# A change to a kernel

A Trainium2 kernel in raw Bass. Each change is traced through the code before it is run; then its result is given, and at the end why.

## The inputs

From the reference program:

~~~python
D_MODEL = 1024
BATCH = 1
SEQ = 512
DEPTH = 1
DEC_BATCH = 8
DEC_SEQ = 1
PAST_LEN = 2048
PAGE_SIZE = 128
M_HEADS = 4
M_HEAD_DIM = 128
M_WIDTH = M_HEADS * M_HEAD_DIM
M_CONV = 4
M_CHUNK = 64
A_HEADS = 8
A_KV_HEADS = 2
A_HEAD_DIM = 64
A_WIDTH = A_HEADS * A_HEAD_DIM
A_GROUP = A_HEADS // A_KV_HEADS
A_SCALE = A_HEAD_DIM ** -0.5
CMP_STRIDE = 16
CMP_BLOCK = 2 * CMP_STRIDE
CMP_HIDDEN = A_HEAD_DIM
SEL_BLOCK = 64
N_SEL = 16
WINDOW = 512
Q_BLOCK = 128
R_HEADS = 8
R_HEAD_DIM = 64
R_WIDTH = R_HEADS * R_HEAD_DIM
R_DECAY_RANK = 64
R_A_RANK = 64
R_GATE_RANK = 128
R_COLS = 3 * R_WIDTH + R_DECAY_RANK + R_A_RANK + R_GATE_RANK
LN_X_EPS = 64e-5
D_FF = ((-(-8 * D_MODEL // 3)) + 255) // 256 * 256
IN_SPLITS = (2 * M_WIDTH, M_WIDTH, M_WIDTH, 2 * M_HEADS,
             A_WIDTH, 6 * A_KV_HEADS * A_HEAD_DIM, 3 * A_HEADS,
             R_COLS, 3 * D_MODEL)
IN_COLS = sum(IN_SPLITS)
RMS_EPS = 1e-6
NEG = -1e30
FORCE = 1e9
~~~

The reference program's inputs, by name, type and shape:

~~~text
x_prompt: float32 [1, 512, 1024]
x_sample: float32 [8, 1, 1024]
cache_cmp_k: float32 [1, 160, 128, 2, 64]
cache_cmp_v: float32 [1, 160, 128, 2, 64]
cache_slc_k: float32 [1, 160, 128, 2, 64]
cache_slc_v: float32 [1, 160, 128, 2, 64]
cache_win_k: float32 [1, 8, 512, 2, 64]
cache_win_v: float32 [1, 8, 512, 2, 64]
state_mlstm_conv: float32 [1, 8, 3, 1024]
state_mlstm_C: float32 [1, 8, 4, 128, 128]
state_mlstm_n: float32 [1, 8, 4, 128]
state_mlstm_m: float32 [1, 8, 4]
state_rwkv_shift: float32 [1, 8, 1, 1792]
state_rwkv: float32 [1, 8, 8, 64, 64]
page_table: int32 [8, 16]
norm1_g: float32 [1, 1024]
w_in: float32 [1, 1024, 8224]
mlstm_if_bias: float32 [1, 2, 4]
mlstm_conv_w: float32 [1, 4, 1024]
mlstm_conv_b: float32 [1, 1024]
nsa_cmp_pe: float32 [1, 2, 32, 64]
nsa_cmp_w1: float32 [1, 2, 2048, 64]
nsa_cmp_w2: float32 [1, 2, 64, 64]
rwkv_mu: float32 [1, 1792]
rwkv_w0: float32 [1, 512]
rwkv_w2: float32 [1, 64, 512]
rwkv_a0: float32 [1, 512]
rwkv_a2: float32 [1, 64, 512]
rwkv_g2: float32 [1, 128, 512]
rwkv_k_k: float32 [1, 512]
rwkv_k_a: float32 [1, 512]
rwkv_r_k: float32 [1, 8, 64]
rwkv_ln_g: float32 [1, 512]
rwkv_ln_b: float32 [1, 512]
w_branch_m: float32 [1, 512, 1024]
w_branch_a: float32 [1, 512, 1024]
w_branch_r: float32 [1, 512, 1024]
w_out: float32 [1, 1024, 1024]
norm2_g: float32 [1, 1024]
w_gate_up: float32 [1, 1024, 5632]
w_down: float32 [1, 2816, 1024]
final_norm_g: float32 [1024]
~~~

## The kernel

This version passes the check below. Parts that the changes do not touch are left out, as marked.

~~~python
from contextlib import ExitStack
import concourse.bass as bass
from concourse import mybir
import numpy as np
F32 = mybir.dt.float32
I32 = mybir.dt.int32
ALU = mybir.AluOpType
ACT = mybir.ActivationFunctionType
AX = mybir.AxisListType
D, T, NS = 1024, 512, 8
TOK = T + NS
HALF = TOK // 2
KT = D // 128
MH, MD = 4, 128
NPAGE, PAGE = 16, 128
NBLK = 33
FF = 2816
FT = FF // 128
RMS_EPS, LN_EPS = 1e-6, 64e-5
NEG = -1e30
RING = 4
CH = 64
NC_ = T // CH
SCALE = 64 ** -0.5
KSCALE = MD ** -0.5
N_RWKV, N_MQK, N_MV, N_MO, N_Q, N_KV = 14, 8, 4, 4, 4, 6
# ... lines 27 to 56 left out
    at, cols, out = 0, {}, []
# ... lines 58 to 62 left out
def block_selector():
    e = np.zeros((128, NPAGE, 2, 64))
    for b in range(32):
        e[b, b // 2, b % 2] = 1.0
    return e.reshape(128, 2048)[0:32].astype(np.float32)
PRM = {}
# ... lines 69 to 73 left out
NPRM = _at
class Counts:
    def __init__(self, nc, ctx, known):
        self.nc, self.ctx, self.known, self.found, self.sems, self.count = nc, ctx, known, {}, {}, {}
    def sem(self, key):
        if key not in self.sems:
            self.sems[key] = self.ctx.enter_context(self.nc.semaphore(key))
        return self.sems[key]
    def _add(self, key, name, n):
        self.count[key] = self.count.get(key, 0) + n
        if name:
            self.found[name] = (key, self.count[key])
        return self.sem(key), n
    def step(self, engine, *name):
        return self._add(engine + "_steps", name, 1)
    def tile_done(self, g):
        return self._add("tile_done", ("tile", g), 1)
    def moved(self, name, *index, lane=""):
        return self._add(f"moved_{name}{lane}", (name, *index), 16)
    def so_far(self, engine):
        return self.sem(engine + "_steps"), self.count[engine + "_steps"]
    def at(self, *name):
        key, value = self.known[name] if self.known else ("pe_steps", 1)
        return self.sem(key), value
def v3(ap, a):
    return ap.rearrange("p (a n) -> p a n", a=a)
def build(nc, io, known, phases):
    ctx = ExitStack()
    with ctx:
        counts = Counts(nc, ctx, known)
        sem, step, tile_done, moved, so_far, at = (counts.sem, counts.step, counts.tile_done, counts.moved,
                                                   counts.so_far, counts.at)
        _, CC = constants()
        NCN = max(b for _, b in CC.values())
        def sb(name, n, dt=F32):
            return ctx.enter_context(nc.sbuf_tensor(name, [128, n], dt))
        PS = ctx.enter_context(nc.psum_tensor("PS", [128, 8, 512], F32))
# ... lines 111 to 117 left out
        def C(name, a=None):
            v = cn[:, CC[name][0]:CC[name][1]]
            return v if a is None else v3(v, a)
        def col(name, i=0):
            a = PRM[name][0] + i
            return prm[:, a:a + 1]
        def region(at, n):
            return arena[:, at:at + n]
        def tiles(ap, n):
            return v3(ap, n)
        def halves(ap):
            return v3(ap, 2)
        def pair(i):
            return PS[:, 2 * i:2 * i + 2, 0:HALF]
        XN = tiles(xn[:, :], KT)
        YR = tiles(yr[:, :], 4)
        id128 = C("ident")
        PIECES = []
        start = {}
        def plan(name, sizes):
            start[name] = len(PIECES)
            PIECES.extend(sizes)
# ... lines 140 to 147 left out
        def weight(g, k):
            s = g % RING
            return ring[:, s * 1024 + k * 128:s * 1024 + (k + 1) * 128]
        def product(pe, g, bank, src, first=True, last=True, kts=8, k0=0):
            pe.wait_ge(*at("weights", g))
            for k in range(kts):
                for half in range(2):
                    ins = nc.tensor.matmul(PS[:, 2 * bank + half, 0:HALF], weight(g, k),
                                           src[:, k0 + k, half * HALF:(half + 1) * HALF],
                                           start=first and k == 0, stop=last and k == kts - 1)
            ins.then_inc(*tile_done(g))
        def meet(eng, name, phase):
            if name + "_steps" in counts.count:
                eng.wait_ge(*so_far(name))
            eng.sem_inc(sem("phase_left"), 1)
            eng.wait_ge(sem("phase_left"), 4 * (phase + 1))
        def bones(pe, src, names, which="bones"):
            for t in range(4):
                for half in range(2):
                    ins = nc.tensor.matmul(PS[:, 2 * t + half, 0:HALF], C(which), src[:, t, half * HALF:(half + 1) * HALF],
                                           start=True, stop=True)
            ins.then_inc(*step("pe", *names))
        ALL8 = PS[:, :, 0:HALF]
        def all8(ap):
            return ap.rearrange("p (t n) -> p t n", t=8)
        X0 = tiles(region(0, KT * TOK), KT)
        SQ = tiles(region(KT * TOK, KT * TOK), KT)
        def norm_pe(pe, tag, sq):
            pe.wait_ge(*at(tag, "squares"))
            for k in range(KT):
                for half in range(2):
                    ins = nc.tensor.matmul(PS[:, 6 + half, 0:HALF], C("ones"), sq[:, k, half * HALF:(half + 1) * HALF],
                                           start=k == 0, stop=k == KT - 1)
            ins.then_inc(*step("pe", tag, "sum"))
        def norm_act(act, tag):
            act.wait_ge(*at(tag, "mean"))
            nc.scalar.activation(rs[:, :], rs[:, :], ACT.Sqrt).then_inc(*step("act", tag, "root"))
            act.wait_ge(*so_far("act"))
        def norm_dve(v, tag, src, sq, dst, gain):
            nc.vector.tensor_tensor(sq, src, src, ALU.mult).then_inc(*step("dve", tag, "squares"))
            v.wait_ge(*so_far("dve"))
            v.wait_ge(*at(tag, "sum"))
            nc.vector.tensor_scalar(halves(rs[:, :]), pair(3), 1.0 / D, RMS_EPS, ALU.mult, ALU.add).then_inc(*step("dve", tag, "mean"))
            v.wait_ge(*so_far("dve"))
            v.wait_ge(*at(tag, "root"))
            nc.vector.reciprocal(rs[:, :], rs[:, :]).then_inc(*step("dve"))
            v.wait_ge(*so_far("dve"))
            for k in range(KT):
                nc.vector.scalar_tensor_tensor(dst[:, k, :], src[:, k, :], col(gain, k), rs[:, :], ALU.mult, ALU.mult).then_inc(*step("dve", tag, "out"))
            v.wait_ge(*so_far("dve"))
        class Norm1:
            def pe(pe):
                pe.wait_ge(*at("cn"))
                norm_pe(pe, "norm1", SQ)
            def act(act):
                norm_act(act, "norm1")
            def dve(v):
                v.wait_ge(*at("x"))
                v.wait_ge(*at("cn"))
                v.wait_ge(*at("prm"))
                norm_dve(v, "norm1", X0, SQ, XN, "g1")
            def pool(p):
                p.dma_start(cn[:, :], io["cn"]).then_inc(*moved("cn"))
                p.dma_start(prm[:, :], io["prm"]).then_inc(*moved("prm"))
                p.dma_start(region(0, KT * TOK), io["x"]).then_inc(*moved("x"))
        a = 0
        def take(n):
            nonlocal a
            a += n
            return region(a - n, n)
# ... lines 218 to 224 left out
        MX = tiles(mixed, 14)
        RC = tiles(raw, 14)
        shift = small_r[:, 0:112].rearrange("p (t b) -> p t b", t=14)
        WS = small_r[:, 112:144].rearrange("p (t b) -> p t b", t=4)
        GL = small_r[:, 144:176].rearrange("p (t c) -> p t c", t=4)
        R_, K_, V_ = MX[:, 0:4, :], MX[:, 4:8, :], MX[:, 8:12, :]
        LW, AA, KK, TMP, G, BN = (tiles(r, 4) for r in (LWr, AAr, KKr, TMPr, Gr, BNr))
# ... lines 232 to 234 left out
        AR = raw[:, 0:4096].rearrange("p (t c k n) -> p t c k n", t=4, c=NC_, k=2)
        BH = tiles(raw[:, 4096:6144], 4)
        KH, CUM = tiles(KHr, 4), tiles(CUMr, 4)
        CUMc = CUMr.rearrange("p (t c n) -> p t c n", t=4, c=NC_)
        ROW = {n: rows[:, i * 2048:(i + 1) * 2048].rearrange("p (c t n) -> p c t n", c=NC_, t=4) for i, n in enumerate("vbk")}
        big = region(14 * TOK + 14 * (TOK + 1), 8192)
        MB = big[:, 0:4096].rearrange("p (c t k n) -> p c t k n", c=NC_, t=4, k=2)
        MK = big[:, 4096:8192].rearrange("p (c t k n) -> p c t k n", c=NC_, t=4, k=2)
        MTt, Tt, TTt = (mixed[:, i * 2048:(i + 1) * 2048].rearrange("p (g n) -> p g n", g=32) for i in range(3))
        Wt = CUMr.rearrange("p (g n) -> p g n", g=32)
        OFF = MB[:, :, :, 0, :].rearrange("p c t n -> p (c t) n")
        Ssr, SAr, SBr = rows[:, 0:2048], rows[:, 2048:4096], rows[:, 4096:6144]
        XU = small_r
        def sview(ap):
            return ap.rearrange("p (b t n) -> p b t n", b=NS, t=4)
        def per_bt(ap):
            return ap.rearrange("p t b -> p b t").unsqueeze(3).broadcast_to([128, NS, 4, 64])
        ST = [sb(f"rwkv_state{i}", 256) for i in range(2)]
        XS, US = sb("rwkv_x", 256), sb("rwkv_u", 256)
        def q4(ap):
            return v3(ap, 4)
        BANKS4 = [PS[:, 0:4, :], PS[:, 4:8, :]]
        def b4(ap):
            return v3(ap, 4)
        def sc(x, t):
            return x[:, :, T:TOK]
        class Rwkv:
            def pe(pe):
# ... lines 263 to 348 left out
                for c in range(NC_):
                    pe.wait_ge(*at("st", c))
                    S = q4(ST[c % 2][:, :])
# ... lines 352 to 366 left out
                    U = q4(US[:, :])
# ... lines 368 to 376 left out
                    for t in range(4):
                        for h in range(2):
# ... lines 379 to 381 left out
                            nc.tensor.matmul(PS[q, 2, n], U[q, t, :], MB[q, c, t, 1, :], start=False, stop=False)
                            ins = nc.tensor.matmul(PS[q, 2, n], ROW["v"][q, c, t, :], MK[q, c, t, 1, :], start=False, stop=True)
                    ins.then_inc(*step("pe", "y_ps", c))
                pe.wait_ge(*at("y_sb", NC_ - 1))
# ... lines 386 to 542 left out
                def wide(name):
                    return C(name).unsqueeze(1).broadcast_to([128, 32, 64])
# ... lines 545 to 590 left out
            def pool(p):
                nc.gpsimd.memset(RC[:, :, 0:1], 0.0).then_inc(*step("pool", "zero_col"))
                p.dma_start(small_r[:, 0:112], io["rwkv_shift"]).then_inc(*moved("shift"))
                p.dma_start(rows[:, 0:1024], io["lora"]).then_inc(*moved("lora"))
                p.wait_ge(*at("raw", 13))
                p.dma_start(io["o_shift"].rearrange("p (t b) -> p t b", t=14), RC[:, :, T:TOK + 1]).then_inc(*moved("shift_out"))
                p.wait_ge(*at("lora_ps", 11))
                p.dma_start(Ssr, io["rwkv_state"]).then_inc(*moved("s_rwkv"))
                p.wait_ge(*at("s_state"))
                p.dma_start(io["o_sS"], Ssr).then_inc(*moved("s_state_out"))
                p.wait_ge(*at("st", NC_))
                p.dma_start(io["o_pS"], ST[NC_ % 2][:, :]).then_inc(*moved("p_state_out"))
                for n in ("shift_out", "s_state_out", "p_state_out"):
                    p.wait_ge(*at(n))
        TOP = 37900
        ym, ya, g24 = region(TOP - 2080, 2080), region(TOP - 4160, 2080), region(TOP - 4680, TOK)
        YM, YA = tiles(ym, 4), tiles(ya, 4)
        a = 0
        qkraw = take(8 * (T + 3))
        QKR = tiles(qkraw, 8)
        SFULL = take(8 * NS * 4).rearrange("p (t b j) -> p t b j", t=8, b=NS)
# ... lines 612 to 614 left out
        QK = tiles(qkr, 8)
        MVr, MOr = take(4 * TOK), take(4 * TOK)
        MV, MO = tiles(MVr, 4), tiles(MOr, 4)
        qkt = take(8 * TOK)
        QKT = tiles(qkt, 8)
        VROW = take(2048).rearrange("p (s h v) -> p s h v", s=4, h=MH)
        KROW = take(2048).rearrange("p (s h v) -> p s h v", s=4, h=MH)
        ATT = take(2 * 512)
        NMB, EMB = take(512), take(512)
        gates = take(24 * 1 + TOK)[:, 0:TOK]
        LI, LF, GA, GB = take(TOK), take(TOK), take(TOK), take(TOK)
        CUMF, UU, MM, MS = take(T), take(T), take(T), take(T)
        ifb = take(2)
        UT = take(16).rearrange("p (s h) -> p s h", s=4)
        WEND = take(16).rearrange("p (s h) -> p s h", s=4)
# ... lines 630 to 632 left out
        BC = take(96)
        SN, KW, QN = take(32), take(32), take(64)
        rD = take(512)
        HS = take(32)
        SC = qkraw[:, 0:4096]
        VD = qkt[:, 0:4096]
        SC4 = v3(SC, 32)
        VD4 = v3(VD, 32)
        class Mlstm:
            def pe(pe):
# ... lines 643 to 653 left out
                for i in range(8):
                    src, h0 = (MV, 0) if i < 4 else (QK, 4)
                    st = i % 4
                    if i >= 4:
# ... lines 658 to 663 left out
                for h in range(MH):
                    if h == 0:
                        pe.wait_ge(*at("m_row", 6))
                        pe.wait_ge(*at("m_row", 7))
                        pe.wait_ge(*at("ut"))
                    else:
                        pe.wait_ge(*at("m_bc", h - 1))
                    nc.tensor.matmul(PS[:, 6, :], C("headsel")[0:4, h * 128:(h + 1) * 128], MM[0:4, :], start=True, stop=True)
# ... lines 672 to 710 left out
            def act(act):
# ... lines 712 to 724 left out
                for n in range(9, 17):
                    act.wait_ge(*at("tile", g0 + n))
                    if n < 13:
                        nc.scalar.copy(halves(MV[:, n - 9, :]), pair(n % 3)).then_inc(*step("act", "m_evac", n))
                    else:
                        nc.scalar.activation(halves(MO[:, n - 13, :]), pair(n % 3), ACT.Sigmoid).then_inc(*step("act", "m_evac", n))
                for t in range(8):
# ... lines 732 to 763 left out
            def dve(v):
# ... lines 765 to 767 left out
                for t in range(8):
# ... lines 769 to 777 left out
                    if t:
                        v.wait_ge(*at("qk_sig", t - 1))
                        nc.vector.scalar_tensor_tensor(QK[:, t - 1, :], QK[:, t - 1, :], 1.0 if t - 1 < 4 else KSCALE,
                                                              QKT[:, t - 1, :], ALU.mult, ALU.mult).then_inc(*step("dve", "qk", t - 1))
                v.wait_ge(*at("qk_sig", 7))
# ... lines 783 to 884 left out
            def pool(p):
                nc.gpsimd.memset(QKR[:, :, 0:3], 0.0).then_inc(*step("pool", "zero_cols"))
                p.dma_start(ifb[0:4, :], io["ifb"]).then_inc(*moved("ifb"))
                p.dma_start(convst.rearrange("p t b j -> p (t b j)")[:, 0:192], io["conv"]).then_inc(*moved("conv_in"))
                p.dma_start(m0[0:4, :], io["mm"]).then_inc(*moved("m0"))
                p.dma_start(SN, io["mn"]).then_inc(*moved("mn"))
                p.wait_ge(*at("conv_in"))
                nc.gpsimd.tensor_copy(SFULL[:, :, :, 0:3], convst).then_inc(*step("pool", "m_conv_in"))
                p.wait_ge(*at("m_stab"))
                p.dma_start(io["o_pm"], MS[0:4, T - 1:T]).then_inc(*moved("pm_out"))
                p.wait_ge(*at("convout"))
                p.dma_start(io["o_conv"], convout.rearrange("p t b j -> p (t b j)")).then_inc(*moved("conv_out"))
                p.dma_start(SC, io["mC"]).then_inc(*moved("mC"))
                n = 0
                p.wait_ge(*at("pC"))
                p.dma_start(io["o_pC"], pC).then_inc(*moved("pC_out"))
                p.dma_start(io["o_pn"], pn).then_inc(*moved("pn_out"))
                p.wait_ge(*at("s_m"))
                p.dma_start(io["o_sm"], mp[0:4, :]).then_inc(*moved("sm_out"))
                p.wait_ge(*at("sn"))
                p.dma_start(io["o_sn"], SN).then_inc(*moved("sn_out"))
                p.wait_ge(*at("sC"))
                p.dma_start(io["o_sC"], SC).then_inc(*moved("sC_out"))
                for x in ("pm_out", "conv_out", "pC_out", "pn_out", "sm_out", "sn_out", "sC_out"):
                    p.wait_ge(*at(x))
        a = 0
        Qr, KVr = take(4 * TOK), take(6 * TOK)
        Q, KV = tiles(Qr, 4), tiles(KVr, 6)
# ... lines 913 to 916 left out
        PEB = take(2)
        KEEP = a
        VR2 = take(1024).rearrange("p (b s f) -> p b s f", b=2, s=4)
        GR = take(96).rearrange("p (s n) -> p s n", s=4)
        HX, HSG = take(64), take(64)
        KC = take(32)
        VC = take(128)
        SCm, MXc, SMc = take(256), take(8), take(8)
        PTC = take(1024)
# ... lines 926 to 930 left out
        UNITS = [(qt, g, br) for qt in range(4) for g in range(2) for br in range(2)]
        KB = [(i, kb) for i, (qt, g, br) in enumerate(UNITS) for kb in range(qt + 1)]
        KB_AT = {x: n for n, x in enumerate(KB)}
        def hid_evac(eng_act, tag, src, kv, n, X, S):
            nc.scalar.activation(X, src, ACT.Identity, bias=PEB[:, kv:kv + 1]).then_inc(*step("act"))
            nc.scalar.activation(S, src, ACT.Sigmoid, bias=PEB[:, kv:kv + 1]).then_inc(*step("act", tag, "hid_parts", n))
        class Attn:
            def pe(pe):
# ... lines 939 to 981 left out
                def cmp_scores(qt):
                    for g in range(2):
                        q = slice(64 * g, 64 * g + 64)
                        for j in range(4):
                            ins = nc.tensor.matmul(PS[:, 4 + g, j * 32:j * 32 + 32], Q[q, j, qt * 128:(qt + 1) * 128],
                                                   KC[q, :], start=True, stop=True)
                    ins.then_inc(*step("pe", "cmp_ps", qt))
                    pe.wait_ge(*at("cmp_p", qt))
                    for h in range(8):
                        ins = nc.tensor.transpose(PS[0:32, 4 + h // 4, h % 4 * 128:h % 4 * 128 + 128], SCm[:, h * 32:h * 32 + 32], id128)
                    ins.then_inc(*step("pe", "cmp_pt_ps", qt))
                    pe.wait_ge(*at("cmp_pt", qt))
                def scores(i):
                    qt, g, br = UNITS[i]
                    W = (qt + 1) * 128
                    q = slice(64 * g, 64 * g + 64)
                    if i >= 1:
                        pe.wait_ge(*at("exp", i - 1))
                    for j in range(4):
                        nc.tensor.matmul(PS[:, j, 0:W], Q[q, j, qt * 128:W], KV[q, (2, 4)[br], 0:W], start=True, stop=False)
                        ins = nc.tensor.matmul(PS[:, j, qt * 128:W], id128, C("causal"), start=False, stop=True)
                    ins.then_inc(*step("pe", "sc_ps", i))
                scores(0)
                for i, (qt, g, br) in enumerate(UNITS):
# ... lines 1006 to 1014 left out
                    if br == 0:
                        if unit >= 2:
                            pe.wait_ge(*at("o_out", unit - 2))
                        nc.tensor.matmul(PS[:, o, :], VC[0:32, :], PTC[0:32, g * 512:(g + 1) * 512], start=True, stop=False)
                    pe.wait_ge(*at("p", i))
                    for kb in range(qt + 1):
# ... lines 1021 to 1026 left out
                        pe.wait_ge(*at("pt", n))
                        ins = nc.tensor.matmul(PS[:, o, :], VR2[:, br, kb, :], PTb[n % 2], start=False, stop=br == 1 and kb == qt)
                        ins.then_inc(*step("pe", "pv", n))
                pe.wait_ge(*so_far("pe"))
            def act(act):
                for n in range(10):
                    act.wait_ge(*at("tile", start["attn"] + n))
                    dst = Q[:, n, :] if n < 4 else KV[:, n - 4, :]
                    nc.scalar.copy(halves(dst), pair(n % 3)).then_inc(*step("act", "a_evac", n))
                act.wait_ge(*at("peb"))
# ... lines 1037 to 1040 left out
                for i, (qt, g, br) in enumerate(UNITS):
# ... lines 1042 to 1048 left out
                    W = (qt + 1) * 128
# ... lines 1050 to 1064 left out
            def dve(v):
# ... lines 1066 to 1109 left out
                def nb(i):
                    W = (UNITS[i][0] + 1) * 128
                    v.wait_ge(*at("sc_ps", i))
                    if i >= 2:
                        v.wait_ge(*at("exp", i - 2))
                    nc.vector.tensor_reduce(NBi[i % 2], PS[:, 0:4, 0:W], AX.X, ALU.max, negate=True).then_inc(*step("dve"))
                    v.wait_ge(*so_far("dve"))
                    nc.vector.tensor_scalar(NBi[i % 2], NBi[i % 2], SCALE, None, ALU.mult).then_inc(*step("dve", "nb", i))
                    v.wait_ge(*so_far("dve"))
                for i, (qt, g, br) in enumerate(UNITS):
# ... lines 1120 to 1129 left out
                    W = (qt + 1) * 128
# ... lines 1131 to 1143 left out
            def pool(p):
                p.dma_start(w1d.rearrange("p kv j l h -> p (kv j l h)"), io["w1d"]).then_inc(*moved("w1d"))
                p.dma_start(w1.rearrange("p kv j l h -> p (kv j l h)"), io["w1"]).then_inc(*moved("w1"))
                p.dma_start(pec, io["pe"]).then_inc(*moved("pe"))
                p.dma_start(w2, io["w2"]).then_inc(*moved("w2"))
                p.wait_ge(*at("a_evac", 9))
                p.dma_start(io["o_kv"], KVr).then_inc(*moved("kv_out"))
                p.wait_ge(*at("kv_out"))
        a = KEEP
        NSLOT = 23
        PG = [take(NPAGE * 384).rearrange("p (g k n) -> p g k n", g=NPAGE, k=3) for _ in range(2)]
        WIN = [take(1026).rearrange("p (k n) -> p k n", k=2) for _ in range(2)]
        HID = take(256)
        HSGs = take(256)
        KCs = take(128)
        QD = take(NS * 8).rearrange("p (b h) -> p b h", b=NS)
        SC_ = take(NSLOT * 64).rearrange("p (s n) -> p s n", s=NSLOT)
        VCs = take(NS * 128).rearrange("p (b f) -> p b f", b=NS)
        MXs, SMs = take(192), take(192)
        MXT = take(1)
        DGm = take(192)
        GBs = take(192)
        spent = w1d.rearrange("p kv j l h -> p (kv j l h)")
        ONEW = spent[:, 2048:4096].rearrange("p (k b f) -> p k b f", k=2, b=NS)
        BSEL = spent[:, 0:2048].rearrange("p (g n) -> p g n", g=NPAGE)
        PGRP = take(16)
        RANK, RSEL = take(NBLK), take(NBLK)
        TOP8 = take(8)
        ADDT = take(16)
        ADD = take(256).rearrange("p (g n) -> p g n", g=NPAGE)
        OUTs = take(64)
        G24D = take(192)
        tab = take(128).bitcast(I32)
        VP = [PG[i].rearrange("p g k n -> p (g k n)")[:, 0:2048].rearrange("p (g f) -> p g f", g=NPAGE) for i in range(2)]
        VPw = [PG[i].rearrange("p g k n -> p (g k n)")[:, 2048:2560].rearrange("p (g f) -> p g f", g=4) for i in range(2)]
        assert a <= TOP - 4680, a
        SLOTS = {"sel": (0, 17), "win": (17, 22), "cmp": (22, 23)}
        def bn(ap):
            return ap.rearrange("p (b h) -> p b h", b=NS)
        class Sample:
            def pe(pe):
                pe.wait_ge(*at("g24d"))
                ins = nc.tensor.matmul(PS[:, 7, 0:192], C("ones")[0:24, :], G24D[0:24, :], start=True, stop=True)
                ins.then_inc(*step("pe", "gb_ps"))
                for i, kv in enumerate((3, 5)):
                    for b in range(NS):
                        ins = nc.tensor.transpose(PS[0:1, 3 + 2 * i + b // 4, b % 4 * 128:b % 4 * 128 + 128], KV[:, kv, T + b:T + b + 1], id128)
                ins.then_inc(*step("pe", "new_v_ps"))
                pe.wait_ge(*at("new_v"))
                pe.wait_ge(*at("gb"))
                pe.wait_ge(*at("qd"))
                for b in range(NS):
                    p_ = PG[b % 2]
                    pe.wait_ge(*at("pages", b))
                    if b >= 1:
                        pe.wait_ge(*at("s_hid_parts", b - 1))
                    for kv in range(2):
                        for g in range(2):
                            q = slice(64 * g, 64 * g + 64)
                            for j in range(2):
                                for l in range(8):
                                    c = (l * 2 + g) * 8
                                    ins = nc.tensor.matmul(PS[q, kv, 1 - j:129 - j], w1[:, kv, j, l, :], p_[:, :, kv, c:c + 8],
                                                           start=j + l == 0, stop=j * 8 + l == 15, skip_group_check=True)
                    ins.then_inc(*step("pe", "s_hid_ps", b))
                    if b >= 1:
                        pe.wait_ge(*at("s_scores", b - 1))
                    for pg in range(NPAGE):
                        ins = nc.tensor.matmul(PS[:, 2, pg * 8:pg * 8 + 8], p_[:, pg, 2, :], QD[:, b, :], start=True, stop=True)
                    nc.tensor.matmul(PS[0:1, 2, 128:136], KV[:, 2, T + b:T + b + 1], QD[:, b, :], start=True, stop=True)
                    pe.wait_ge(*at("win", b))
                    for i in range(4):
                        nc.tensor.matmul(PS[:, 2, 136 + i * 8:144 + i * 8], WIN[b % 2][:, 0, i * 128:(i + 1) * 128], QD[:, b, :], start=True, stop=True)
                    ins = nc.tensor.matmul(PS[0:1, 2, 168:176], KV[:, 4, T + b:T + b + 1], QD[:, b, :], start=True, stop=True)
                    ins.then_inc(*step("pe", "s_sc_ps", b))
                    pe.wait_ge(*at("s_hid", b))
                    if b >= 1:
                        pe.wait_ge(*at("s_cmp_scores", b - 1))
                    for g in range(2):
                        q = slice(64 * g, 64 * g + 64)
                        nc.tensor.matmul(PS[q, 3, 0:127], w2[q, 0:64], HID[q, 0:127], start=True, stop=True)
                    for g in range(2):
                        q = slice(64 * g, 64 * g + 64)
                        ins = nc.tensor.matmul(PS[0:127, 4 + g, 0:64], HID[q, 128:255], w2[q, 64:128], start=True, stop=True)
                    ins.then_inc(*step("pe", "s_kvc_ps", b))
                    pe.wait_ge(*at("s_kvc", b))
                    ins = nc.tensor.matmul(PS[0:127, 6, 0:8], KCs[:, 0:127], QD[:, b, :], start=True, stop=True)
                    ins.then_inc(*step("pe", "s_cmp_ps", b))
                def softmax(br):
                    pe.wait_ge(*at("s_max", br))
                    ins = nc.tensor.transpose(PS[0:64, 0, 0:128], MXs[:, 0:64], id128)
                    ins.then_inc(*step("pe", "s_maxt_ps", br))
                    pe.wait_ge(*at("s_maxd", br))
                    ins = nc.tensor.matmul(PS[:, 1, 0:64], C("ones")[0:64, :], DGm[0:64, 0:64], start=True, stop=True)
                    ins.then_inc(*step("pe", "s_maxb_ps", br))
                    pe.wait_ge(*at("s_sum", br))
                    ins = nc.tensor.matmul(PS[:, 2, 0:64], C("ones"), SMs[:, 0:64], start=True, stop=True)
                    ins.then_inc(*step("pe", "s_sum_ps", br))
# ... lines 1242 to 1250 left out
                pe.wait_ge(*at("blocksel"))
                for pg in range(NPAGE):
                    ins = nc.tensor.matmul(PS[:, 3, pg * 16:pg * 16 + 16], BSEL[0:32, pg, :], ADDT[0:32, :], start=True, stop=True)
                ins.then_inc(*step("pe", "add_ps"))
                softmax("sel")
                softmax("win")
                pe.wait_ge(*at("s_p"))
                pe.wait_ge(*at("new_v"))
                for b in range(NS):
                    o = slice(b * 8, b * 8 + 8)
                    pe.wait_ge(*at("pages_v", b))
                    for pg in range(NPAGE):
                        nc.tensor.matmul(PS[:, 6, o], VP[b % 2][:, pg, :], SC_[:, pg, o], start=pg == 0, stop=False)
                    nc.tensor.matmul(PS[:, 6, o], ONEW[0:1, 0, b, :], SC_[0:1, 16, o], start=False, stop=False)
                    for i in range(4):
                        nc.tensor.matmul(PS[:, 6, o], VPw[b % 2][:, i, :], SC_[:, 17 + i, o], start=False, stop=False)
                    nc.tensor.matmul(PS[:, 6, o], ONEW[0:1, 1, b, :], SC_[0:1, 21, o], start=False, stop=False)
                    ins = nc.tensor.matmul(PS[:, 6, o], VCs[0:127, b, :], SC_[0:127, 22, o], start=False, stop=True)
                    ins.then_inc(*step("pe", "s_pv", b))
                pe.wait_ge(*so_far("pe"))
            def act(act):
                for b in range(NS):
                    act.wait_ge(*at("s_hid_ps", b))
                    if b >= 1:
                        act.wait_ge(*at("s_kvc_ps", b - 1))
                    for kv in range(2):
                        nc.scalar.activation(HID[:, kv * 128:kv * 128 + 127], PS[:, kv, 1:128], ACT.Identity, bias=PEB[:, kv:kv + 1]).then_inc(*step("act"))
                        nc.scalar.activation(HSGs[:, kv * 128:kv * 128 + 127], PS[:, kv, 1:128], ACT.Sigmoid, bias=PEB[:, kv:kv + 1]).then_inc(*step("act", "s_hid_parts", b))
                for br in ("cmp", "sel", "win"):
                    act.wait_ge(*at("s_sub", br))
                    a_, b_ = SLOTS[br]
                    nc.scalar.activation(SC_[:, a_:b_, :], SC_[:, a_:b_, :], ACT.Exp).then_inc(*step("act", "s_exp", br))
            def dve(v):
                nc.vector.memset(SC_, NEG).then_inc(*step("dve", "sc_zero"))
                v.wait_ge(*so_far("dve"))
                nc.vector.tensor_tensor(G24D[0:24, :].rearrange("p (r b h) -> p r b h", r=3, b=NS),
# ... lines 1287 to 1298 left out
                for b in range(NS):
                    o = slice(b * 8, b * 8 + 8)
                    v.wait_ge(*at("s_sc_ps", b))
                    nc.vector.tensor_scalar(SC_[:, 0:16, o], PS[:, 2, 0:128].rearrange("p (s h) -> p s h", s=16), SCALE, None, ALU.mult).then_inc(*step("dve"))
                    nc.vector.tensor_scalar(SC_[0:1, 16, o], PS[0:1, 2, 128:136], SCALE, None, ALU.mult).then_inc(*step("dve"))
                    nc.vector.tensor_scalar(SC_[:, 17:21, o], PS[:, 2, 136:168].rearrange("p (s h) -> p s h", s=4), SCALE, None, ALU.mult).then_inc(*step("dve"))
                    nc.vector.tensor_scalar(SC_[0:1, 21, o], PS[0:1, 2, 168:176], SCALE, None, ALU.mult).then_inc(*step("dve", "s_scores", b))
                    v.wait_ge(*at("s_hid_parts", b))
                    nc.vector.tensor_tensor(v3(HID, 2)[:, :, 0:127], v3(HID, 2)[:, :, 0:127], v3(HSGs, 2)[:, :, 0:127], ALU.mult).then_inc(*step("dve", "s_hid", b))
                    v.wait_ge(*so_far("dve"))
                    v.wait_ge(*at("s_kvc_ps", b))
                    nc.vector.tensor_copy(KCs[:, 0:127], PS[:, 3, 0:127]).then_inc(*step("dve"))
                    nc.vector.tensor_copy(v3(VCs[0:127, b, :], 2), PS[0:127, 4:6, 0:64]).then_inc(*step("dve", "s_kvc", b))
                    v.wait_ge(*at("s_cmp_ps", b))
                    nc.vector.tensor_scalar(SC_[0:127, 22, o], PS[0:127, 6, 0:8], SCALE, None, ALU.mult).then_inc(*step("dve", "s_cmp_scores", b))
                v.wait_ge(*so_far("dve"))
                nc.vector.tensor_scalar(SC_[:, 17, :], SC_[:, 17, :], C("first"), None, ALU.add).then_inc(*step("dve"))
                v.wait_ge(*so_far("dve"))
                def softmax(br, gate):
                    a_, b_ = SLOTS[br]
                    n = b_ - a_
                    S = SC_[:, a_:b_, :]
# ... lines 1321 to 1336 left out
                    if br == "cmp":
                        nc.vector.tensor_tensor(MXs[:, 64:128], SC_[:, 22, :], SMs[:, 64:128], ALU.mult).then_inc(*step("dve"))
                        v.wait_ge(*so_far("dve"))
                        nc.vector.tensor_reduce(PGRP, MXs[:, 64:128].rearrange("p (g j) -> p g j", j=4), AX.X, ALU.add).then_inc(*step("dve", "pgrp"))
# ... lines 1341 to 1366 left out
                v.wait_ge(*at("add_ps"))
                nc.vector.tensor_copy(ADD, PS[:, 3, 0:256].rearrange("p (g n) -> p g n", g=NPAGE)).then_inc(*step("dve"))
                v.wait_ge(*so_far("dve"))
                S4 = SC_[:, 0:16, :].rearrange("p s (g j) -> p s g j", j=4)
                for j in range(4):
                    nc.vector.tensor_tensor(S4[:, :, :, j], S4[:, :, :, j], ADD, ALU.add).then_inc(*step("dve"))
                v.wait_ge(*so_far("dve"))
                softmax("sel", 1)
                softmax("win", 2)
                v.wait_ge(*at("s_pv", NS - 1))
                O = PS[:, 6, 0:64].rearrange("p (b h) -> p b h", b=NS)
                for g in range(2):
                    q = slice(64 * g, 64 * g + 64)
                    nc.vector.tensor_copy(YA[q, :, T:TOK], O[q, :, 4 * g:4 * g + 4].rearrange("p b j -> p j b")).then_inc(*step("dve", "ya"))
            def pool(p):
                p.dma_start(BSEL[0:32].rearrange("p g n -> p (g n)"), io["blocksel"]).then_inc(*moved("blocksel"))
                for b in range(NS):
                    if b >= 2:
                        p.wait_ge(*at("s_sc_ps", b - 2))
                        p.wait_ge(*at("win_out", b - 2))
                    p.dma_start(WIN[b % 2][:, :, 0:512], io["win"][:, b]).then_inc(*moved("win", b, lane=b % 2))
                    nc.gpsimd.tensor_copy(WIN[b % 2][:, :, 512:513], KV[:, 4:6, T + b:T + b + 1]).then_inc(*step("pool"))
                    p.wait_ge(*so_far("pool"))
                    p.wait_ge(*at("win", b))
                    p.dma_start(io["o_winp"][b].rearrange("k p n -> p k n"), WIN[b % 2][:, :, 1:513]).then_inc(*moved("win_out", b, lane=b % 2))
                for b in (NS - 2, NS - 1):
                    p.wait_ge(*at("win_out", b))
        a = 0
        MGr = take(KT * TOK)
        MG = tiles(MGr, KT)
        SG = [take(TOK) for _ in range(2)]
        PR = [take(TOK) for _ in range(2)]
        X2r = take(KT * TOK)
        X2 = tiles(X2r, KT)
        SQ2 = take(KT * TOK)
        assert a < TOP - 4680
        BR = (YM, YA, YR)
        class Merge:
            def pe(pe):
                for i in range(24):
                    g = start["merge"] + 2 * i
                    if i >= 2:
                        pe.wait_ge(*at("gate_sig", i - 2))
                    product(pe, g, i % 2, XN)
                    if i >= 2:
                        pe.wait_ge(*at("gated", i - 2))
                    product(pe, g + 1, 2 + i % 2, BR[i % 3], kts=4)
                for m in range(8):
                    if m == 0:
                        pe.wait_ge(*at("merged"))
                    if m >= 4:
                        pe.wait_ge(*at("x2", m - 4))
                    product(pe, start["out"] + m, m % 4, MG)
                pe.wait_ge(*so_far("pe"))
            def act(act):
                for i in range(24):
                    act.wait_ge(*at("tile", start["merge"] + 2 * i))
                    if i >= 2:
                        act.wait_ge(*at("gated", i - 2))
                    nc.scalar.activation(halves(SG[i % 2]), pair(i % 2), ACT.Sigmoid).then_inc(*step("act", "gate_sig", i))
            def dve(v):
                for i in range(24):
                    m, b = i // 3, i % 3
                    v.wait_ge(*at("gate_sig", i))
                    v.wait_ge(*at("tile", start["merge"] + 2 * i + 1))
                    dst = MG[:, m, :] if b == 0 else PR[i % 2]
                    nc.vector.tensor_tensor(halves(dst), pair(2 + i % 2), halves(SG[i % 2]), ALU.mult).then_inc(*step("dve", "gated", i))
                    v.wait_ge(*so_far("dve"))
# ... lines 1435 to 1441 left out
            def pool(p):
                p.dma_start(X2r, io["x"]).then_inc(*moved("x_again"))
# ... lines 1444 to 1446 left out
        H = tiles(Hr, FT)
        SGF = [region(0, TOK), region(TOK, TOK)]
        YF = tiles(SQ2, KT)
        class Ffn:
            def pe(pe):
                norm_pe(pe, "norm2", SQ2t)
                pe.wait_ge(*at("norm2", "out"))
                for i in range(FT):
                    g = start["up"] + 2 * i
                    if i >= 2:
                        pe.wait_ge(*at("up_sig", i - 2))
                        pe.wait_ge(*at("h", i - 2))
                    product(pe, g, i % 2, XN)
                    product(pe, g + 1, 2 + i % 2, XN)
                pe.wait_ge(*at("h", FT - 1))
                for m in range(8):
                    g = start["down"] + 3 * m
                    if m >= 4:
                        pe.wait_ge(*at("x3", m - 4))
                    for i, (k0, k1) in enumerate(((0, 8), (8, 16), (16, 22))):
                        product(pe, g + i, m % 4, H, first=i == 0, last=i == 2, kts=k1 - k0, k0=k0)
                pe.wait_ge(*at("x3", 7))
                norm_pe(pe, "normf", SQ2t)
                pe.wait_ge(*so_far("pe"))
            def act(act):
                norm_act(act, "norm2")
                for i in range(FT):
                    act.wait_ge(*at("tile", start["up"] + 2 * i))
                    if i >= 2:
                        act.wait_ge(*at("h", i - 2))
                    nc.scalar.activation(halves(SGF[i % 2]), pair(i % 2), ACT.Sigmoid).then_inc(*step("act", "up_sig", i))
                norm_act(act, "normf")
# ... lines 1479 to 1491 left out
            def pool(p):
                p.wait_ge(*at("normf", "out"))
                p.dma_start(io["o_y"], xn[:, :]).then_inc(*moved("y_out"))
                p.wait_ge(*at("y_out"))
        table = {"norm1": Norm1, "rwkv": Rwkv, "mlstm": Mlstm, "attn": Attn, "sample": Sample, "merge": Merge, "ffn": Ffn}
        order = [table[n] for n in phases]
        block = ctx.enter_context(nc.Block())
        def run(eng, name, programs):
            for i, program in enumerate(programs):
                program(eng)
                meet(eng, name, i)
        LAST = {"norm1": 0, "rwkv": 14, "mlstm": 31, "attn": 41, "sample": 41, "merge": 97, "ffn": len(PIECES)}
        n_tiles = LAST[phases[-1]]
        @block.sync
        def _(sp):
            def page(b, pg):
                n_pool = io["pages"].shape[0]
                return sp.value_load(tab[0:1, b * NPAGE + pg:b * NPAGE + pg + 1], min_val=0, max_val=n_pool - 1)
            def sample_pages():
                sp.wait_ge(sem("phase_left"), 4 * 4)
                sp.dma_start(tab[0:1, :], io["table"]).then_inc(*moved("table"))
                sp.wait_ge(*at("table"))
                for b in range(NS):
                    if b >= 2:
                        sp.wait_ge(*at("s_sc_ps", b - 2))
                        sp.wait_ge(*at("s_hid_ps", b - 2))
                    for pg in range(NPAGE):
                        sp.dma_start(PG[b % 2][:, pg], io["pages"][bass.ds(page(b, pg), 1)].rearrange("a p k n -> p (a k) n")).then_inc(
                            *moved("pages", b, lane=b % 2))
                for b in range(NS):
                    if b < 2:
                        sp.wait_ge(*at("s_sc_ps", NS - 2 + b))
                        sp.wait_ge(*at("s_hid_ps", NS - 2 + b))
                    else:
                        sp.wait_ge(*at("s_pv", b - 2))
                    for pg in range(NPAGE):
                        sp.dma_start(VP[b % 2][:, pg], io["pages_v"][bass.ds(page(b, pg), 1)].rearrange("a p n -> p (a n)")).then_inc(
                            *moved("pages_v", b, lane=b % 2))
                    sp.dma_start(VPw[b % 2], io["win_v"][:, b]).then_inc(*moved("pages_v", b, lane=b % 2))
            for g in range(n_tiles):
                if g == start["merge"] + RING:
                    sample_pages()
                if g >= RING:
                    sp.wait_ge(sem("tile_done"), g - RING + 1)
                n = PIECES[g] * 128
                sp.dma_start(ring[:, g % RING * 1024:g % RING * 1024 + n], io["w"][g, :, 0:n]).then_inc(
                    *moved("weights", g, lane=g % RING))
        @block.tensor
        def _(eng):
            run(eng, "pe", [phase.pe for phase in order])
        @block.scalar
        def _(eng):
            run(eng, "act", [phase.act for phase in order])
        @block.vector
        def _(eng):
            run(eng, "dve", [phase.dve for phase in order])
        @block.gpsimd
        def _(eng):
            run(eng, "pool", [phase.pool for phase in order])
        return counts.found
OUTS = {"o_y": (128, KT * TOK), "o_kv": (128, 6 * TOK), "o_winp": (NS, 2, 128, 512),
# ... lines 1553 to 1555 left out
def pack(i):
    f = np.float32
    A = {k: np.asarray(v) for k, v in i.items()}
    def per_feature(v):
        v = v.reshape(-1, v.shape[-1] // 128, 128)
        return v.transpose(2, 1, 0).reshape(128, -1)
    w_in = A["w_in"][0]
    sizes = (1024, 512, 512, 8, 512, 768, 24, 1792, 3072)
    at = np.concatenate([[0], np.cumsum(sizes)])
# ... lines 1565 to 1569 left out
    def add(w):
        k, n = w.shape[0] // 128, w.shape[1] // 128
        t = np.zeros((n, 128, 8, 128), f)
        t[:, :, 0:k] = w.reshape(k, 128, n, 128).transpose(2, 1, 0, 3)
        tiles.append(t)
# ... lines 1575 to 1612 left out
    def chunked(c):
        c = c[0].reshape(-1, 8, 8, 2, 2, 64)
        return c.transpose(0, 3, 5, 2, 4, 1).reshape(-1, 128, 128)
    keys = A["cache_slc_k"][0].reshape(-1, 128, 128).transpose(0, 2, 1)
    vals = A["cache_slc_v"][0].reshape(-1, 128, 128)
    out["pages"] = np.stack([chunked(A["cache_cmp_k"]), chunked(A["cache_cmp_v"]), keys], 2)
    out["pages_v"] = vals
    out["win"] = np.stack([A["cache_win_k"][0].reshape(NS, 512, 128).transpose(2, 0, 1),
                           A["cache_win_v"][0].reshape(NS, 512, 128).transpose(2, 0, 1)], 2)
    out["win_v"] = A["cache_win_v"][0].reshape(NS, 4, 128, 128).transpose(2, 0, 1, 3)
    out["table"] = A["page_table"].reshape(1, 128)
    w1 = A["nsa_cmp_w1"][0].reshape(2, 2, 8, 2, 64, 64)
    out["w1"] = w1.transpose(3, 4, 0, 1, 2, 5).reshape(128, 2 * 2 * 8 * 64)
# ... lines 1626 to 1632 left out
PHASES = ("norm1", "rwkv", "mlstm", "attn", "sample", "merge", "ffn")
def kernel(**inputs):
# ... lines 1635 to 1640 left out
    for _ in range(2):
        nc = _bacc.Bacc("TRN2", target_bir_lowering=False, num_devices=1)
        arrays, io = {}, {}
        for name, a in packed.items():
            arrays["in_" + name] = a
            io[name] = nc.dram_tensor("in_" + name, a.shape, _mybir.dt.from_np(a.dtype), kind="ExternalInput").ap()
        for name, shape in OUTS.items():
            io[name] = nc.dram_tensor(name, shape, F32, kind="ExternalOutput").ap()
# ... lines 1649 to 1668 left out
~~~

## The check

Each version is built for the chip and then run in the instruction-level simulator with its race detector on. The run must end, and the outputs must be finite and agree with the reference within bounds. A version can fail by a data race, a semaphore race, a deadlock, NaN or inf, wrong values, a read of memory that it has not written, or a refusal by the build. The simulator fills memory that was never written with NaN and refuses most reads of bytes that still belong to an earlier tile. The race detector takes semaphore waits and drains, with what follows from them, as order. Queue order serves between TensorE's matmuls and transposes, except in the row-tile case below; on another engine it does not order a compute instruction's write after an earlier compute instruction's read, whatever the distance. It also counts as data races, when nothing orders them, two engines on one PSUM bank and 32-partition quadrant, reads included; two matmuls from different row tiles of one tiling mode into one bank and quadrant; and two Pool instructions in which different Q7 cores both read or both write the same 16 partitions, the cores being counted from each operand's start partition. A wait on an engine's compute instruction covers its earlier compute instructions. Most reads of SBUF or PSUM bytes last written under another tensor's name are refused, padding included.

## Change 1, to the kernel above

~~~diff
--- before.py
+++ after.py
@@ -1153,8 +1153,8 @@
         NSLOT = 23
         PG = [take(NPAGE * 384).rearrange("p (g k n) -> p g k n", g=NPAGE, k=3) for _ in range(2)]
         WIN = [take(1026).rearrange("p (k n) -> p k n", k=2) for _ in range(2)]
-        HID = take(256)
-        HSGs = take(256)
+        HIDS = take(512)
+        HID, HSGs = HIDS[:, 0:256], HIDS[:, 256:512]
         KCs = take(128)
         QD = take(NS * 8).rearrange("p (b h) -> p b h", b=NS)
         SC_ = take(NSLOT * 64).rearrange("p (s n) -> p s n", s=NSLOT)
@@ -1174,12 +1174,33 @@
         OUTs = take(64)
         G24D = take(192)
         tab = take(128).bitcast(I32)
-        VP = [PG[i].rearrange("p g k n -> p (g k n)")[:, 0:2048].rearrange("p (g f) -> p g f", g=NPAGE) for i in range(2)]
-        VPw = [PG[i].rearrange("p g k n -> p (g k n)")[:, 2048:2560].rearrange("p (g f) -> p g f", g=4) for i in range(2)]
+        NV = 6
+        VP = [PG[i // 3].rearrange("p g k n -> p (g k n)")[:, i % 3 * 2048:(i % 3 + 1) * 2048].rearrange("p (g f) -> p g f", g=NPAGE)
+              for i in range(NV)]
+        VPw = [ap.rearrange("p (g f) -> p g f", g=4) for ap in [take(512) for _ in range(NV - 1)] + [HIDS]]
         assert a <= TOP - 4680, a
         SLOTS = {"sel": (0, 17), "win": (17, 22), "cmp": (22, 23)}
         def bn(ap):
             return ap.rearrange("p (b h) -> p b h", b=NS)
+        def page(queue, b, pg):
+            n_pool = io["pages"].shape[0]
+            return bass.ds(queue.value_load(tab[0:1, b * NPAGE + pg:b * NPAGE + pg + 1], min_val=0, max_val=n_pool - 1), 1)
+        def key_pages(queue, b, lane):
+            if b >= 2:
+                queue.wait_ge(*at("s_sc_ps", b - 2))
+                queue.wait_ge(*at("s_hid_ps", b - 2))
+            for pg in range(lane, NPAGE, 2):
+                queue.dma_start(PG[b % 2][:, pg], io["pages"][page(queue, b, pg)].rearrange("a p k n -> p (a k) n")).then_inc(
+                    *moved("pages", b, lane, lane=2 * lane + b % 2))
+        def value_pages(queue, b, lane):
+            if b < NV:
+                queue.wait_ge(*at("s_sc_ps", NS - 2 + b // 3))
+                queue.wait_ge(*at("s_kvc_ps", NS - 2 + b // 3))
+            else:
+                queue.wait_ge(*at("s_pv", b - NV))
+            for pg in range(lane, NPAGE, 2):
+                queue.dma_start(VP[b % NV][:, pg], io["pages_v"][page(queue, b, pg)].rearrange("a p n -> p (a n)")).then_inc(
+                    *moved("pages_v", b, lane, lane=NV * lane + b % NV))
         class Sample:
             def pe(pe):
                 pe.wait_ge(*at("g24d"))
@@ -1194,7 +1215,8 @@
                 pe.wait_ge(*at("qd"))
                 for b in range(NS):
                     p_ = PG[b % 2]
-                    pe.wait_ge(*at("pages", b))
+                    for lane in range(2):
+                        pe.wait_ge(*at("pages", b, lane))
                     if b >= 1:
                         pe.wait_ge(*at("s_hid_parts", b - 1))
                     for kv in range(2):
@@ -1258,12 +1280,14 @@
                 pe.wait_ge(*at("new_v"))
                 for b in range(NS):
                     o = slice(b * 8, b * 8 + 8)
-                    pe.wait_ge(*at("pages_v", b))
+                    for lane in range(2):
+                        pe.wait_ge(*at("pages_v", b, lane))
+                    pe.wait_ge(*at("windows_v", b))
                     for pg in range(NPAGE):
-                        nc.tensor.matmul(PS[:, 6, o], VP[b % 2][:, pg, :], SC_[:, pg, o], start=pg == 0, stop=False)
+                        nc.tensor.matmul(PS[:, 6, o], VP[b % NV][:, pg, :], SC_[:, pg, o], start=pg == 0, stop=False)
                     nc.tensor.matmul(PS[:, 6, o], ONEW[0:1, 0, b, :], SC_[0:1, 16, o], start=False, stop=False)
                     for i in range(4):
-                        nc.tensor.matmul(PS[:, 6, o], VPw[b % 2][:, i, :], SC_[:, 17 + i, o], start=False, stop=False)
+                        nc.tensor.matmul(PS[:, 6, o], VPw[b % NV][:, i, :], SC_[:, 17 + i, o], start=False, stop=False)
                     nc.tensor.matmul(PS[:, 6, o], ONEW[0:1, 1, b, :], SC_[0:1, 21, o], start=False, stop=False)
                     ins = nc.tensor.matmul(PS[:, 6, o], VCs[0:127, b, :], SC_[0:127, 22, o], start=False, stop=True)
                     ins.then_inc(*step("pe", "s_pv", b))
@@ -1380,15 +1404,18 @@
                     nc.vector.tensor_copy(YA[q, :, T:TOK], O[q, :, 4 * g:4 * g + 4].rearrange("p b j -> p j b")).then_inc(*step("dve", "ya"))
             def pool(p):
                 p.dma_start(BSEL[0:32].rearrange("p g n -> p (g n)"), io["blocksel"]).then_inc(*moved("blocksel"))
+                p.wait_ge(*at("table"))
                 for b in range(NS):
+                    key_pages(p, b, 1)
                     if b >= 2:
-                        p.wait_ge(*at("s_sc_ps", b - 2))
                         p.wait_ge(*at("win_out", b - 2))
                     p.dma_start(WIN[b % 2][:, :, 0:512], io["win"][:, b]).then_inc(*moved("win", b, lane=b % 2))
                     nc.gpsimd.tensor_copy(WIN[b % 2][:, :, 512:513], KV[:, 4:6, T + b:T + b + 1]).then_inc(*step("pool"))
                     p.wait_ge(*so_far("pool"))
                     p.wait_ge(*at("win", b))
                     p.dma_start(io["o_winp"][b].rearrange("k p n -> p k n"), WIN[b % 2][:, :, 1:513]).then_inc(*moved("win_out", b, lane=b % 2))
+                for b in range(NS):
+                    value_pages(p, b, 1)
                 for b in (NS - 2, NS - 1):
                     p.wait_ge(*at("win_out", b))
         a = 0
@@ -1504,30 +1531,15 @@
         n_tiles = LAST[phases[-1]]
         @block.sync
         def _(sp):
-            def page(b, pg):
-                n_pool = io["pages"].shape[0]
-                return sp.value_load(tab[0:1, b * NPAGE + pg:b * NPAGE + pg + 1], min_val=0, max_val=n_pool - 1)
             def sample_pages():
                 sp.wait_ge(sem("phase_left"), 4 * 4)
                 sp.dma_start(tab[0:1, :], io["table"]).then_inc(*moved("table"))
                 sp.wait_ge(*at("table"))
                 for b in range(NS):
-                    if b >= 2:
-                        sp.wait_ge(*at("s_sc_ps", b - 2))
-                        sp.wait_ge(*at("s_hid_ps", b - 2))
-                    for pg in range(NPAGE):
-                        sp.dma_start(PG[b % 2][:, pg], io["pages"][bass.ds(page(b, pg), 1)].rearrange("a p k n -> p (a k) n")).then_inc(
-                            *moved("pages", b, lane=b % 2))
+                    key_pages(sp, b, 0)
                 for b in range(NS):
-                    if b < 2:
-                        sp.wait_ge(*at("s_sc_ps", NS - 2 + b))
-                        sp.wait_ge(*at("s_hid_ps", NS - 2 + b))
-                    else:
-                        sp.wait_ge(*at("s_pv", b - 2))
-                    for pg in range(NPAGE):
-                        sp.dma_start(VP[b % 2][:, pg], io["pages_v"][bass.ds(page(b, pg), 1)].rearrange("a p n -> p (a n)")).then_inc(
-                            *moved("pages_v", b, lane=b % 2))
-                    sp.dma_start(VPw[b % 2], io["win_v"][:, b]).then_inc(*moved("pages_v", b, lane=b % 2))
+                    value_pages(sp, b, 0)
+                    sp.dma_start(VPw[b % NV], io["win_v"][:, b]).then_inc(*moved("windows_v", b))
             for g in range(n_tiles):
                 if g == start["merge"] + RING:
                     sample_pages()
~~~

### Trace

1. The hunks in the diff's order.
- `HIDS = take(512)`, with `HID` and `HSGs` as its halves: same total size, one arena range.
- `NV = 6`; `VP[i]` is a third of `PG[i // 3]`; `VPw[0..4]` are new 512-column takes and `VPw[5]` is `HIDS`. Helpers `page`, `key_pages` and `value_pages` are added. Keys are `moved_pages0..3` and `moved_pages_v0..11`.
- PE waits `pages` for two lanes.
- PE waits `pages_v` for two lanes plus `windows_v`, and indexes by `b % NV`.
- Pool waits `table`, issues odd key pages and odd value pages, and loses its own `s_sc_ps` wait.
- SP issues even pages through the helpers, and the window values on `moved("windows_v", b)`.

2. Does `VP` stay inside `PG`? One `PG` is 16*384 = 6144 columns. i=0 covers 0:2048, i=2 covers 4096:6144, and i=3 starts again in `PG[1]`. `i % 3 * 2048 + 2048` never exceeds 6144. Each `VPw` view holds 4*128 = 512 columns, and `HIDS` is 512 wide.

3. Space is against `assert a <= TOP - 4680`, which is 33220 columns. The Sample takes sum so: PG 12288, WIN 2052, HIDS 512, KCs 128, QD 64, SC_ 1472, VCs 1024, MXs/SMs 384, MXT 1, DGm/GBs 384, PGRP 16, RANK/RSEL 66, TOP8 8, ADDT 16, ADD 256, OUTs 64, G24D 192, tab 128. That is 19055, plus 5*512 = 2560, giving 21615. So `KEEP` may be at most 11605. The printed parts of `KEEP` are Q and KV 5200, PEB 2, `w1d` at least 4096 (the slices of `spent`), and `w1` 2*2*8*64 = 2048; that is 11346. `w2` needs 128, so 11474, and 131 columns (524 bytes) remain for `pec`, whose take is among the lines left out. One column per (kv, j, l) would be 32. The total cannot be closed exactly; the printed lines show no overflow.

4. Are the key pages in place before PE reads? For b=0, SP loads pages 0,2,..,14 on `moved_pages0` and Pool loads 1,3,..,15 on `moved_pages2`: eight DMAs, 128 counts each. PE waits both full totals. For b=2 both queues wait `s_sc_ps` 0 and `s_hid_ps` 0, and PE passed `pages` 0 before either, so the second batch on the key (to 256) cannot feed the first wait. b=7 uses keys 1 and 3, total 512, after `s_sc_ps` 5. The separate lane per queue and parity keeps these waits exact.

5. Can Pool read `tab`? `p.wait_ge(*at("table"))` precedes the first `value_load`, and SP's DMA fills `tab[0:1, :]` after `phase_left` reaches 16. Pool enters Sample only after meeting the same 16. `io["table"]` is 128 entries, and the last index is 7*16+15 = 127. The index is written before it is loaded.

6. Is the removed Pool wait missed? WIN reuse for b=2 needs PE's reads of `WIN[0]`, covered by `s_sc_ps` 0, and the store, covered by `win_out` 0. `key_pages(p, b, 1)` carries the former on the same queue before the WIN DMA. The order is kept.

7. Does splitting the pages make a cycle? At b=0 Pool issues its keys, then `win` 0; PE needs both. At b=2 Pool needs `s_sc_ps` 0, which PE gives after `win` 0. At the value loop Pool needs `s_kvc_ps` 6, then 7; PE reaches both without value pages. For b=6 both queues wait `s_pv` 0, whose inputs (`pages_v` 0 from both lanes, `windows_v` 0) are issued earlier. Every wait has an earlier source, so the queues advance.

8. Value pages overwrite key pages. b=0..2 write `PG[0]` after `s_sc_ps` 6 and `s_kvc_ps` 6, and the last reader of `PG[0]` is b=6's hid and score matmuls. b=3..5 write `PG[1]` after index 7. b=6 writes `VP[0]` after `s_pv` 0, and b=7 writes `VP[1]` after `s_pv` 1. Keys for `pages_v` are 0..5 on SP and 6..11 on Pool; b=6 reuses key 0 after `s_pv` 0, which PE increments past its own `pages_v` 0 wait.

9. Does `VPw[5] = HIDS` clobber live data? Its DMA at b=5 follows `s_kvc_ps` 7. PE reads `HID` last in the matmuls before that step, and it waited `s_hid` 7, where DVE reads `HSGs`. Act's writes come before that through `s_hid_parts` 7. The move from `s_hid_ps` to `s_kvc_ps` covers this alias.

10. Window values: what does each wait count? The line is `.then_inc(*moved("windows_v", b))`, with no `lane`. In `moved` the key is then `moved_windows_v` for all b, and the found values are 16, 32, 48, 64, 80, 96, 112, 128. The old code put this DMA on `moved_pages_v{b % 2}`, where b+2 waited for `s_pv` b.

11. Can two of these be in flight together? On SP at b=0 the guard is `s_kvc_ps` 6; then come eight page DMAs and window 0. At b=1 and b=2 the same guard has already passed, so windows 1 and 2 follow with no wait on window 0. For b=3,4,5 the guard is `s_kvc_ps` 7, which does not depend on any window. PE meets `at("windows_v", 0)`, value 16, only after the softmax steps. So up to six DMAs add to one semaphore with no wait between them.

12. Does queue order on SP save it? The Trainium skill's page "DMA: Bandwidth & Descriptors" says completion is not FIFO per issuing engine, and that two in-flight DMAs sharing one semaphore let a wait for the earlier one pass on the later one's counts; it asks for one semaphore per in-flight slot. Window 0 may have 15 counts and window 1 one, and `>= 16` passes while part of `VPw[0]` is unwritten.

13. Does another PE wait order window 0? `pages_v` 0 uses other keys and its DMAs are issued before window 0. `pages_v` 1 on SP is issued later, and PE waits for it only at b=1, after its reads of `VPw[0]`. Nothing closes it: waits 16 to 80 for b=0..4 can each be met by increments of later windows. The wait of 96 for b=5 is exact, because window 6 needs `s_pv` 0 and by then PE has only passed b=0; but window 6 may be in flight while PE waits at b=1..5, so even 96 can be met early.

14. Weighing: the address aliases, page semaphores and queue progress hold, and space is narrow with one unseen term. The certain fault is the single `moved_windows_v` semaphore. It is a wait that different increments can meet, and the read of `VPw` unordered with its DMA is its consequence. The forecast is that the race detector reports a semaphore race on `windows_v`.

Verdict before the run: it fails with a semaphore race (chance of passing: 6 in 100).

### Result

The version failed with a semaphore race.

~~~text
SemaphoreRace: PE (I-6867) waits for semaphore $111 moved_windows_v >= 16, which can be met by SP (I-1163) (incremented it to 16) and also by SP (I-1738) (incremented it to 96): on hardware the wait may pass after either.
~~~

## Trying a fix

Steps 10 to 13 find it: all window loads add to `moved_windows_v`, so PE's wait for 16 (window 0) can also pass after SP's increment to 96 (window 5). Each of the six slots needs its own semaphore, as the page loads have.

~~~diff
--- before.py
+++ after.py
@@ -1540,5 +1540,5 @@
                 for b in range(NS):
                     value_pages(sp, b, 0)
-                    sp.dma_start(VPw[b % NV], io["win_v"][:, b]).then_inc(*moved("windows_v", b))
+                    sp.dma_start(VPw[b % NV], io["win_v"][:, b]).then_inc(*moved("windows_v", b, lane=b % NV))
             for g in range(n_tiles):
                 if g == start["merge"] + RING:
~~~

Windows 0 to 5 then have a semaphore each. Windows 6 and 7 reuse two of them, to 32, only after `s_pv` 0 and 1, which PE signals past its waits for 16. The names `moved_windows_v0` to `moved_windows_v5` are new, and the five extra semaphores add to a total not printed in full. Buffers and addresses stay unchanged. A fault hidden by the first report remains possible, but the page waits and aliases recount cleanly. Chance of passing: 90 in 100.

The patched version passed the check.

The run confirms that the report on the window loads is gone and that the check finds no other fault behind it; the patched version was not run on a chip. The patch cures the fault: each of the six slots gets its own semaphore, and no wait is added. It gives up no overlap and no part of the change, only five more semaphores. The printed code shows no other place to mend.

## Why change 1 failed

The deciding rule is the Trainium skill's, in "DMA: Bandwidth & Descriptors": each DMA's 16 counts come from engines that finish independently, so loads in flight together need a semaphore per slot where a wait counts only some of them. Before the change this load raised `moved_pages_v` on lane `b % 2`, and load b+2 waited for `s_pv` b. A chip would likely be harmed too, since PE could read `VPw[0]` before it has fully landed (not run).

The trace in hindsight. The forecast was right, and by the real cause; steps 10 to 12 decided it. Step 13 is false where it says "The wait of 96 for b=5 is exact". Load 6 may be issued after `s_pv` 0, while PE has still to pass b=5, so its counts can fill 96; the same sentence ends by admitting this. Only the wait of 128 needs every increment. The same step's claim that the `pages_v` 0 loads are issued before window 0 holds for SP's eight only; Pool issues the other eight with no order against window 0. Step 3 left the space total open because the take of `pec` is not printed; the result settles it, since the build accepted the version. The patched version passed with the aliases and page waits of steps 4 to 9 untouched.

To carry over. When a change deepens the buffering of a DMA stream, count how many loads its guards allow in flight, in the added side stream (here the window values) as well as the main one. Where a wait leaves out some increments on its semaphore, each of those must be ordered after the wait or after the increments that it counts; where that does not hold, give each slot its own semaphore. The eight page loads of one batch on one queue may share one, since PE waits for all eight.
